# Reordered contraction in the last input slab with an early split of the transposed p, plus rescheduled x loads and start-up row statistics

A Trainium2 kernel in raw Bass, reviewed for correctness before it was run.

## The reference

~~~python
import jax, jax.numpy as jnp
from jax import lax
import numpy as np
D_MODEL = 2048
BATCH = 1
SEQ = 1024
DEPTH = 1
D_MIX = D_MODEL
D_HGRN = D_MIX // 2
D_GLA = D_MIX - D_HGRN
HGRN_DK = 128
HGRN_HEADS = D_HGRN // HGRN_DK
HGRN_DV = D_HGRN // HGRN_HEADS
GLA_HEADS = 4
GLA_DK_TOTAL = D_GLA // 2
GLA_DK = GLA_DK_TOTAL // GLA_HEADS
GLA_DV = D_GLA // GLA_HEADS
GLA_GATE_RANK = 16
GLA_GATE_TAU = 16.0
PLE_DIM = 256
CHUNK = 64
EPS = 1e-6
IN_SPLITS = [D_HGRN, D_HGRN, D_HGRN, D_HGRN,
             GLA_DK_TOTAL, GLA_DK_TOTAL, D_GLA, D_GLA,
             GLA_GATE_RANK]
D_IN = sum(IN_SPLITS)
kernel_name = "hgrn2_gla_parallel_heads_ple"
def rms_norm(x, w):
    xf = x.astype(jnp.float32)
    y = xf * lax.rsqrt(jnp.mean(xf * xf, axis=-1, keepdims=True) + EPS)
    return (y * w.astype(jnp.float32)).astype(x.dtype)
def chunk_gated_linear_attention(q, k, v, log_g, scale):
    B, T, H, dk = q.shape
    dv = v.shape[-1]
    n = T // CHUNK
    def to_chunks(a):
        a = a.astype(jnp.float32).reshape(B, n, CHUNK, H, a.shape[-1])
        return jnp.transpose(a, (1, 0, 3, 2, 4))
    qc, kc, vc, gc = to_chunks(q * scale), to_chunks(k), to_chunks(v), to_chunks(log_g)
    causal = jnp.tril(jnp.ones((CHUNK, CHUNK), dtype=bool))[:, :, None]
    def step(S, inp):
        q_c, k_c, v_c, g_c = inp
        b = jnp.cumsum(g_c, axis=2)
        diff = b[:, :, :, None, :] - b[:, :, None, :, :]
        decay = jnp.where(causal, jnp.exp(jnp.where(causal, diff, 0.0)), 0.0)
        attn = jnp.einsum('bhik,bhjk,bhijk->bhij', q_c, k_c, decay)
        o = (jnp.einsum('bhij,bhjv->bhiv', attn, v_c)
             + jnp.einsum('bhik,bhkv->bhiv', q_c * jnp.exp(b), S))
        b_last = b[:, :, -1:, :]
        S = (jnp.exp(b_last[:, :, 0, :])[..., None] * S
             + jnp.einsum('bhjk,bhjv->bhkv', k_c * jnp.exp(b_last - b), v_c))
        return S, o
    S0 = jnp.zeros((B, H, dk, dv), jnp.float32)
    _, o = lax.scan(step, S0, (qc, kc, vc, gc))
    return jnp.transpose(o, (1, 0, 3, 2, 4)).reshape(B, T, H, dv)
def head_readout(o, norm_w, gate, n_heads, dv, dtype):
    B, T = o.shape[:2]
    o = rms_norm(o, norm_w.reshape(n_heads, dv))
    g = jax.nn.silu(gate.astype(jnp.float32)).reshape(B, T, n_heads, dv)
    return (o * g).reshape(B, T, n_heads * dv).astype(dtype)
def setup_inputs(seed: int = 0) -> dict:
    key = jax.random.key(seed)
    ks = jax.random.split(key, 16)
    f32 = jnp.float32
    nrm = lambda k, shape, s: (jax.random.normal(k, shape, f32) * s)
    gain = lambda k, shape: 1.0 + 0.02 * jax.random.normal(k, shape, f32)
    return {
        "x": jax.random.normal(ks[0], (BATCH, SEQ, D_MODEL), f32),
        "p": jax.random.normal(ks[1], (DEPTH, BATCH, SEQ, PLE_DIM), f32),
        "norm_mix_w": gain(ks[2], (DEPTH, D_MODEL)),
        "w_in": nrm(ks[3], (DEPTH, D_MODEL, D_IN), D_MODEL ** -0.5),
        "hgrn_lb": nrm(ks[4], (DEPTH + 1, D_HGRN), 0.1),
        "gla_gate_w2": nrm(ks[5], (DEPTH, GLA_GATE_RANK, GLA_DK_TOTAL), GLA_GATE_RANK ** -0.5),
        "gla_gate_b": nrm(ks[6], (DEPTH, GLA_DK_TOTAL), 0.01),
        "hgrn_norm_w": gain(ks[7], (DEPTH, D_HGRN)),
        "gla_norm_w": gain(ks[8], (DEPTH, D_GLA)),
        "w_out": nrm(ks[9], (DEPTH, D_MIX, D_MODEL), D_MIX ** -0.5),
        "ple_proj": nrm(ks[10], (DEPTH, PLE_DIM, D_MODEL), PLE_DIM ** -0.5),
        "ple_norm_w": gain(ks[11], (DEPTH, D_MODEL)),
        "ple_gate_norm_w": gain(ks[12], (DEPTH, D_MODEL)),
        "ple_gate_w": nrm(ks[13], (DEPTH, D_MODEL, D_MODEL), D_MODEL ** -0.5),
        "ple_gate_b": nrm(ks[14], (DEPTH, D_MODEL), 0.01),
        "final_norm_w": gain(ks[15], (D_MODEL,)),
    }
def reference(x, p, norm_mix_w, w_in, hgrn_lb, gla_gate_w2, gla_gate_b, hgrn_norm_w,
              gla_norm_w, w_out, ple_proj, ple_norm_w, ple_gate_norm_w, ple_gate_w,
              ple_gate_b, final_norm_w):
    B, T, _ = x.shape
    dtype = x.dtype
    lb_all = jnp.cumsum(jax.nn.softmax(hgrn_lb.astype(jnp.float32), axis=0), axis=0)
    offsets = np.cumsum(IN_SPLITS)[:-1].tolist()
    h = x
    for i in range(DEPTH):
        u = rms_norm(h, norm_mix_w[i])
        proj = u @ w_in[i]
        hq, hf, hi, hz, gq, gk, gv, gz, glr = jnp.split(proj, offsets, axis=-1)
        lb = lb_all[i]
        f = lb + (1.0 - lb) * jax.nn.sigmoid(hf.astype(jnp.float32))
        hshape = (B, T, HGRN_HEADS, HGRN_DK)
        o_h = chunk_gated_linear_attention(
            jax.nn.silu(hq.astype(jnp.float32)).reshape(hshape),
            (1.0 - f).reshape(hshape),
            hi.reshape(B, T, HGRN_HEADS, HGRN_DV),
            jnp.log(f).reshape(hshape),
            HGRN_DK ** -0.5)
        y_h = head_readout(o_h, hgrn_norm_w[i], hz, HGRN_HEADS, HGRN_DV, dtype)
        gate_logit = glr.astype(jnp.float32) @ gla_gate_w2[i].astype(jnp.float32) + gla_gate_b[i]
        log_a = jax.nn.log_sigmoid(gate_logit) / GLA_GATE_TAU
        gshape = (B, T, GLA_HEADS, GLA_DK)
        o_g = chunk_gated_linear_attention(
            gq.reshape(gshape), gk.reshape(gshape),
            gv.reshape(B, T, GLA_HEADS, GLA_DV), log_a.reshape(gshape),
            GLA_DK ** -0.5)
        y_g = head_readout(o_g, gla_norm_w[i], gz, GLA_HEADS, GLA_DV, dtype)
        y = jnp.concatenate([y_h, y_g], axis=-1) @ w_out[i]
        h = h + y.astype(dtype)
        e = rms_norm(p[i] @ ple_proj[i], ple_norm_w[i])
        gate = jax.nn.sigmoid(rms_norm(h, ple_gate_norm_w[i]) @ ple_gate_w[i] + ple_gate_b[i])
        h = h + (gate * e).astype(dtype)
    return rms_norm(h, final_norm_w)
_drawn_inputs = setup_inputs
def setup_inputs(seed=0):
    import zlib
    import numpy as np
    out = dict(_drawn_inputs(seed))
    spreads = {}
    factors = {'norm_mix_w': 3.28,
     'hgrn_lb': 8.0,
     'gla_gate_b': 30.002,
     'hgrn_norm_w': 86.989,
     'gla_norm_w': 91.462,
     'ple_norm_w': 200.0,
     'ple_gate_norm_w': 64.0,
     'ple_gate_b': 200.0,
     'final_norm_w': 20.712}
    for name, (base, spread) in spreads.items():
        noise = np.random.default_rng([zlib.crc32(name.encode()), seed]).standard_normal(out[name].shape)
        drawn = base * np.exp(spread * noise) if base else spread * noise
        out[name] = __import__('jax').numpy.asarray(drawn.astype(out[name].dtype))
    for name, factor in factors.items():
        out[name] = (out[name] * factor).astype(out[name].dtype)
    return out
~~~

## The kernel before

This version passed the check below.

Parts that the change does not touch are left out, as marked.

~~~python
from contextlib import ExitStack
import numpy as np
import concourse.bass as bass
from concourse import mybir
F32 = mybir.dt.float32
F32R = mybir.dt.float32r
U8 = mybir.dt.uint8
ALU = mybir.AluOpType
ACT = mybir.ActivationFunctionType
AX = mybir.AxisListType
P = 128
SEQ, D = 1024, 2048
KT = D // P
HALVES = 2
TH = SEQ // HALVES
C = 128
NC_ = TH // C
LEVELS = 7
NH, NG = 8, 4
HEADS = NH + NG
PLE = 256
RANK = 16
EPS = 1e-6
SCALE = float(P) ** -0.5
TAU = 16.0
LN_MIN = 1e-19
D_H = D // 2
SLABS_H, SLABS_G = 4, 6
I_SLABS = NH * SLABS_H + NG * SLABS_G
E_SLABS, E_TILES = 2, KT
O_SLAB = I_SLABS + E_SLABS
G_SLAB = O_SLAB + KT
SLABS = G_SLAB + KT
E_TILE = I_SLABS
O_TILE = E_TILE + E_TILES
G_TILE = O_TILE + KT
TILES = G_TILE + KT
assert SLABS % 2 == 0 and TILES % 2 == 0
SIGS = 3 * HEADS + KT
SIGMOIDS = 3 * NH + 2 * NG + KT
# ... lines 41 to 71 left out
def build(nc, x, p, slabs, w_glr, w2, vec, lb_rows, masks, restart, ident_d, out, e_scratch):
    with ExitStack() as ctx:
        def sb(name, shape, dt=F32):
            return ctx.enter_context(nc.sbuf_tensor(name, shape, dt))
        def sem(name):
            return ctx.enter_context(nc.semaphore(name))
# ... lines 78 to 144 left out
        def bank(name):
            return ctx.enter_context(nc.psum_tensor(name, [P, 512], F32))
# ... lines 147 to 196 left out
        act_steps, vec_steps = sem("act_steps"), sem("vec_steps")
        def tile_done(h, o):
            return h * TILES + (o + 3)
        def out_copied(h, n):
            if h < HALVES - 1:
                return ft_copied, h * 16 + (n + 1)
            return (ft_copied_act, n // 2 + 1) if n % 2 else (ft_copied, h * 16 + (n // 2 + 1))
        def tile_free(h, half_no):
            return h * (TILES // 2) + (half_no + 2)
        block = ctx.enter_context(nc.Block())
        @block.sync
        def _(sp):
            for t in range(3):
                sp.dma_start(x_in[:, t, :], x[0, t]).then_inc(x_loaded[t], 16)
            sp.dma_start(x_in[:, 3, 0:D // 2], x[0, 3][:, 0:D // 2]).then_inc(x_loaded[3], 16)
            sp.dma_start(x_in[:, 3, D // 2:D], x[0, 3][:, D // 2:D]).then_inc(x_end_loaded, 16)
            for dst, src in ((ident[:, :], ident_d), (vecs[:, :], vec)):
                sp.dma_start(dst, src).then_inc(first_loaded, 16)
            def load_constants():
                for dst, src in ((lb_sb[:, :, :], lb_rows), (w2_sb[0:2 * RANK, :], w2),
                                 (mask_f32, masks), (restart_sb[:, :], restart)):
                    sp.dma_start(dst, src).then_inc(const_loaded, 16)
                sp.dma_start(glr_raw, w_glr).then_inc(glrw_loaded, 16)
            def load_slab(h, s, first=False):
                g = h * SLABS + s
                for j in range(2):
                    if not first:
                        sp.wait_ge(w_lo_ready, g * 2 + (j + 1))
                    sp.dma_start(w_raw[j][:, :], slabs[bass.ds(s, 1), j, :, :].rearrange("o p n -> (o p) n")
                                 ).then_inc(raw_loaded[j], 16)
            def store_out(h, n):
                sp.wait_ge(*out_copied(h, n))
                sp.dma_start(out[h, n // 4][:, n % 4 * 512:(n % 4 + 1) * 512], stage[n % 4]).then_inc(out_stored[n % 4], 16)
            for h in range(HALVES):
                first_slabs = 5
# ... lines 232 to 238 left out
                with sp.Fori(first_slabs, I_SLABS) as s:
                    load_slab(h, s)
                sp.wait_ge(ontr_ready, h * HEADS + (HEADS - 1))
                sp.dma_start(p_raw.rearrange("p (t n) -> p t n", t=4), p[h]).then_inc(p_loaded, 16)
                load_slab(h, I_SLABS)
                load_slab(h, I_SLABS + 1)
                def store_e(e):
                    sp.wait_ge(acc_free[e % 2], tile_free(h, (E_TILE + e) // 2))
                    sp.dma_start(e_scratch[e], e_buf[e % 2]).then_inc(e_stored[e % 2], 16)
                for e in range(E_TILES):
                    store_e(e)
                    if e == 3:
                        load_slab(h, O_SLAB)
                for u in range(2):
                    sp.wait_ge(e_stored[u], h * 128 + 128)
                def load_x_block(c, par, wait):
                    if wait:
                        sp.wait_ge(xbt_ready, h * KT + (c - 1))
                    sp.dma_start(x_blk[par].rearrange("p (t n) -> p t n", t=4),
                                 x[h].rearrange("t p d -> p t d")[:, :, bass.ds(c * P, P)]).then_inc(xb_loaded[par], 16)
                load_x_block(0, 0, False)
                load_x_block(1, 1, False)
                load_slab(h, O_SLAB + 1)
                load_slab(h, O_SLAB + 2)
                with sp.Fori(0, (KT - 2) // 2) as i:
                    for par in range(2):
                        load_x_block(i * 2 + (2 + par), par, True)
                        load_slab(h, i * 2 + (O_SLAB + 3 + par))
                sp.wait_ge(h_added, h * KT + KT)
                def load_e(c, par, wait):
                    if wait:
                        sp.wait_ge(e_used, h * KT + (c - 1))
                    sp.dma_start(e_in[par], e_scratch[bass.ds(c, 1), :, :].rearrange("o p n -> (o p) n")
                                 ).then_inc(e_loaded[par], 16)
                load_e(0, 0, False)
                load_e(1, 1, False)
                load_slab(h, G_SLAB + 1)
                if h < HALVES - 1:
                    for t in range(4):
                        sp.dma_start(x_in[:, t, :], x[h + 1, t]).then_inc(x_loaded[t], 16)
                with sp.Fori(0, (KT - 2) // 2) as i:
                    for par in range(2):
                        load_slab(h, i * 2 + (G_SLAB + 2 + par))
                        load_e(i * 2 + (2 + par), par, True)
            for n in range(16):
                store_out(HALVES - 1, n)
            for u in range(4):
                sp.wait_ge(out_stored[u], HALVES * 64 + 16)
        @block.gpsimd
        def _(pool):
            for s, credit in ((out_stored[0], 16), (out_stored[1], 16), (out_stored[2], 16), (out_stored[3], 16),
                              (w_lo_ready, 2), (acc_ready, 2), (acc_free[0], 1), (acc_free[1], 1), (xt_copied, 2),
                              (ls_ready, 1), (o_copied, 1), (y_ready, 1), (masked, 2)):
                pool.sem_inc(s, credit)
            with pool.Fori(0, HALVES * SLABS // 2) as i:
                for par in range(2):
                    for j in range(2):
                        pool.wait_ge(w_hi_ready, i * 4 + (2 * par + j + 1))
                        nc.gpsimd.tensor_tensor(w_lo[par][:, j, :], w_raw[j][:, :],
                                                w_hi[par][:, j, :].bitcast(F32), ALU.subtract
                                                ).then_inc(w_lo_ready, 1)
        @block.tensor
        def _(pe):
            def passes(ps, lhs_hi, lhs_lo, rhs_hi, rhs_lo, start, stop):
                nc.tensor.matmul(ps, lhs_lo, rhs_hi, start=start, stop=False)
                nc.tensor.matmul(ps, lhs_hi, rhs_lo, start=False, stop=False)
                return nc.tensor.matmul(ps, lhs_hi, rhs_hi, start=False, stop=stop)
            def slab(h, s, par, half_no, hooks=None, act_from=None, last_use=False):
                hooks = hooks or {}
                pe.wait_ge(acc_free[par], h * (TILES // 2) + (half_no + 1))
                g = h * SLABS + s
                for k in range(KT):
                    if k % 8 == 0:
                        pe.wait_ge(w_hi_ready, g * 2 + (k // 8 + 1))
                        pe.wait_ge(w_lo_ready, g * 2 + (k // 8 + 3))
                    if act_from is not None:
                        pe.wait_ge(act_hi_ready, h * (3 * KT) + (act_from + k + 1))
                        pe.wait_ge(act_lo_ready, h * (3 * KT) + (act_from + k + 1))
                    cols = slice((k % 8) * P, (k % 8 + 1) * P)
                    last = passes(acc[par][:, :], w_hi[par][:, k // 8, cols], w_lo[par][:, k // 8, cols],
                                  act_hi[:, k, :], act_lo[:, k, :], k == 0, k == KT - 1)
                    if k == KT - 1:
                        last.then_inc(acc_ready, 1)
                    elif last_use and k % 4 == 3:
                        last.then_inc(act_free, 1)
                    if k in hooks:
                        hooks[k]()
            def v_transpose(R, nb, h, half_no):
                pe.wait_ge(glrt_ready, h + 1)
                pe.wait_ge(acc_free[nb - 1], tile_free(h, half_no))
                pe.wait_ge(y_ready, R + 1)
                for vb in range(nb):
                    for c in range(NC_):
                        last = nc.tensor.transpose((tr_ps, ms_ps)[vb][:, c * P:(c + 1) * P],
                                                   v_feat[:, vb * TH + c * C:vb * TH + (c + 1) * C], ident[:, :])
                last.then_inc(vtr_ready, 1)
            def k_transpose(R):
                pe.wait_ge(kt_ready, R + 1)
                pe.wait_ge(v_ready, R + 1)
                for c in range(NC_):
                    last = nc.tensor.transpose(tr_ps[:, c * P:(c + 1) * P], kt[:, c * C:(c + 1) * C], ident[:, :])
                last.then_inc(kttr_ready, 1)
# ... lines 341 to 364 left out
            def readout(R, nb):
# ... lines 366 to 373 left out
                last.then_inc(o_ready, 1)
            def o_transpose(R, nb, logit_no=None):
                pe.wait_ge(on_ready, R + 1)
                if logit_no is not None:
# ... lines 378 to 383 left out
            def gate_logits(R, m):
                pe.wait_ge(dg_ready, R)
                pe.wait_ge(hv_ready, R + 1)
                nc.tensor.matmul(ms_ps[:, :], w2_now[0:2 * RANK, :], glr_t[0:2 * RANK, :],
                                 start=True, stop=True).then_inc(logit_ready, 1)
            def levels(R, ls):
                return {k: (lambda l=l: level(R, l)) for k, l in ls}
            def hgrn_iteration(h, n, rec, first_hooks=None):
                r0 = h * HEADS + n
                hooks = first_hooks or [{}, {}, {}, {}]
                if rec:
                    R = r0 - 1
# ... lines 396 to 403 left out
            def gla_iteration(h, m, rec_nb, last=False):
                r0 = h * HEADS + (m + NH)
                R = r0 - 1
                hooks = [{7: lambda: k_transpose(R), 15: lambda: state_update(R, rec_nb)},
                         levels(R, ((2, 0), (6, 1), (10, 2), (14, 3))),
                         levels(R, ((2, 4), (6, 5), (10, 6))),
                         {1: lambda: gate_logits(r0, m), 7: lambda: readout(R, rec_nb)},
                         {13: lambda: o_transpose(R, rec_nb, (h * SIGS + (m * 3 + (3 * NH + 2))))}, {}]
                def own_v():
                    v_transpose(r0, 2, h, m * 3 + NH * SLABS_H // 2)
                if last:
                    hooks[4][11] = hooks[4].pop(13)
                    hooks[4].update(levels(r0, ((14, 0),)))
                    hooks[5] = levels(r0, ((3, 1), (6, 2), (10, 3), (13, 4)))
                    hooks[5][1] = own_v
                    hooks[5][5] = lambda: k_transpose(r0)
                    hooks[5][8] = lambda: state_update(r0, 2)
                    hooks[5][14] = lambda: transpose_p(h, r0)
                else:
                    hooks[5][11] = own_v
                for j in range(SLABS_G):
                    slab(h, m * SLABS_G + (NH * SLABS_H + j), j % 2,
                         m * 3 + (NH * SLABS_H // 2 + j // 2), hooks[j], last_use=last and j == SLABS_G - 1)
            def transpose_p(h, R):
                pe.wait_ge(p_loaded, h * 16 + 16)
                pe.wait_ge(ktpos_ready, R + 1)
                pe.wait_ge(dg_ready, R + 1)
                for k in range(2):
                    for t in range(4):
                        last = nc.tensor.transpose((tr_ps, ms_ps)[k][:, t * P:(t + 1) * P],
                                                   p_raw[:, t * PLE + k * P:t * PLE + (k + 1) * P], ident[:, :])
                    last.then_inc(ptr_ready, 1)
            pe.wait_ge(first_loaded, 16 * 2)
            pe.wait_ge(const_ready, 1)
            ring = [lv_ps[0], lv_ps[1], so_ps[0], so_ps[1], tr_ps]
            def transpose_x(h, k):
                if k >= len(ring):
                    pe.wait_ge(act_lo_ready, h * (3 * KT) + (k - len(ring) + 1))
# ... lines 442 to 472 left out
            for h in range(HALVES):
# ... lines 474 to 488 left out
                R = h * HEADS + (HEADS - 1)
                pe.wait_ge(pT_hi, h * 2 + 2)
                pe.wait_ge(pT_lo, h * 2 + 2)
                hooks = {1: lambda: level(R, 5), 4: lambda: level(R, 6), 7: lambda: readout(R, 2)}
                for e in range(E_TILES):
                    s, par, o = I_SLABS + e // 8, e % 2, E_TILE + e
                    if e % 8 == 0:
                        pe.wait_ge(w_hi_ready, (h * SLABS + s) * 2 + 2)
                        pe.wait_ge(w_lo_ready, (h * SLABS + s) * 2 + 4)
                    pe.wait_ge(acc_free[par], h * (TILES // 2) + (o // 2 + 1))
                    cols = slice((e % 8) * P, (e % 8 + 1) * P)
                    for k in range(2):
                        last = passes(acc[par][:, :], w_hi[s % 2][:, k, cols], w_lo[s % 2][:, k, cols],
                                      act_hi[:, KT - 2 + k, :], act_lo[:, KT - 2 + k, :], k == 0, k == 1)
                    last.then_inc(acc_ready, 1)
                    if e in hooks:
                        hooks[e]()
                def e_rows():
                    pe.wait_ge(y_ready, h * HEADS + (HEADS + 1))
                    pe.wait_ge(e_added, h * E_TILES + E_TILES)
                    nc.tensor.matmul(ms_ps[:, :], ones[:, :], sq_sum[:, :], start=True, stop=True).then_inc(rows_ready, 1)
                def o_pair(i, first=False, last=False):
                    for par in range(2):
                        c = i * 2 + par
# ... lines 513 to 530 left out
                o_pair(KT // 2 - 1, last=True)
                def g_pair(i, first=False, last=False):
                    for par in range(2):
                        hooks = {}
                        if first and par == 0:
                            def h_rows():
                                pe.wait_ge(h_added, h * KT + KT)
                                pe.wait_ge(xt_copied, h * KT + (KT + 2))
                                nc.tensor.matmul(ms_ps[:, :], ones[:, :], sq_sum[:, :], start=True,
                                                 stop=True).then_inc(rows_ready, 1)
                            hooks = {11: h_rows}
                        if last and par == 1 and h < HALVES - 1:
# ... lines 543 to 548 left out
                g_pair(KT // 2 - 1, last=True)
            pe.wait_ge(g2_ready, (HALVES - 1) * KT + 12)
            for n in range(3):
                transpose_out(HALVES - 1, n)
# ... lines 553 to 556 left out
        def _(act):
            st = Steps(act, act_steps, lambda: nc.scalar.copy(act_dummy[:, :], vecs[:, 0:1]))
            A = nc.scalar.activation
            act.preload_act_table_set("natural_log_exp_and_others")
            def split_weights(h, s, par, prev_tile, js=(0, 1)):
                act.wait_ge(acc_ready, h * TILES + (prev_tile + 3))
                g = h * SLABS + s
                for j in js:
                    act.wait_ge(raw_loaded[j], g * 16 + 16)
                    nc.scalar.copy(w_hi[par][:, j, :], w_raw[j][:, :]).then_inc(w_hi_ready, 1)
            def softplus(h, no, src, ready_sem, ready_val, bias=None):
                act.wait_ge(ready_sem, ready_val)
                act.wait_ge(ls_ready, h * SIGS + (no + 1))
                st.mark(A(t1, src, ACT.Abs) if bias is None else A(t1, src, ACT.Abs, bias=bias))
                st.wait()
                st.mark(A(t1, t1, ACT.Exp, scale=-1.0))
                st.wait()
                A(t1, t1, ACT.Ln, bias=1.0).then_inc(sp_ready, 1)
            def sigmoid(h, no):
                act.wait_ge(ls_ready, h * SIGS + (no + 2))
                A(t2, t2, ACT.Exp).then_inc(sig_ready, 1)
            def wait_act_free(h, stage_no, k):
                if k % 4 == 0:
                    if k < 12:
                        act.wait_ge(act_free, h * 9 + stage_no * 3 + (k // 4 + 1))
                    else:
                        act.wait_ge(acc_ready, tile_done(h, (E_TILE, G_TILE, TILES)[stage_no] - 1))
            def y_high(h, k):
                wait_act_free(h, 0, k)
                nc.scalar.copy(act_hi[:, k, :], feat[:, k, :]).then_inc(act_hi_ready, 1)
            def rec_decays(R):
                act.wait_ge(kt_arg, R + 1)
                A(kt, kt, ACT.Exp).then_inc(kt_exp, 1)
                A(qb, b_t, ACT.Exp).then_inc(qb_exp, 1)
                A(e_last, b_t[:, C - 1:TH:C], ACT.Exp).then_inc(elast_ready, 1)
            def rec_level(R, l):
                act.wait_ge(lv_arg, R * LEVELS + (l + 1))
                A(x_lv[l % 2], x_lv[l % 2], ACT.Exp).then_inc(lv_exp, 1)
            def k_copy(R):
                act.wait_ge(kttr_ready, R + 1)
                nc.scalar.copy(kt_pos, tr_ps[:, :]).then_inc(ktpos_ready, 1)
                act.wait_ge(dgps_ready, R + 1)
                nc.scalar.copy(diag, ms_ps[:, 0:NC_]).then_inc(dg_ready, 1)
            def v_copy_feat(h, o, par, vb):
                act.wait_ge(acc_ready, tile_done(h, o))
                A(v_feat[:, vb * TH:(vb + 1) * TH], acc[par][:, :], ACT.Copy).then_inc(acc_free[par], 1)
            def v_copy(R, nb):
                act.wait_ge(vtr_ready, R + 1)
                v = v_pos[:, 0:NC_ * nb * P].rearrange("p (c b n) -> p c b n", b=nb, n=P)
                for vb in range(nb):
                    ins = nc.scalar.copy(v[:, :, vb, :], (tr_ps, ms_ps)[vb][:, :].rearrange("p (c n) -> p c n", n=P))
                    ins.then_inc(v_ready, 1) if vb == nb - 1 else st.mark(ins)
            def o_squares(R, nb):
                act.wait_ge(o_copied, R + 2)
                for c in range(NC_):
                    ins = A(junk[:, c * nb * P:(c + 1) * nb * P], on_pos[:, c * nb * P:(c + 1) * nb * P],
                            ACT.Square, accum_out=o_ss[:, c:c + 1])
                    ins.then_inc(oss_ready, 1) if c == NC_ - 1 else st.mark(ins)
                act.wait_ge(ovar_ready, R + 1)
                st.mark(A(o_tmp, o_var, ACT.Ln))
# ... lines 617 to 623 left out
            def hgrn_iteration(h, n):
                r0 = h * HEADS + n
                R = r0 - 1
# ... lines 627 to 649 left out
            def gla_iteration(h, m, rec_nb, last=False):
                r0 = h * HEADS + (m + NH)
                R = r0 - 1
# ... lines 653 to 676 left out
                    rec_level(r0, 0)
                    rec_level(r0, 1)
                    rec_level(r0, 2)
                    v_copy(r0, 2)
                split_weights(h, s + 6, 0, s + 4)
                if last:
                    rec_level(r0, 3)
                    k_copy(r0)
                softplus(h, sg + 1, acc[0][:, :], acc_ready, tile_done(h, s + 4))
                sigmoid(h, sg + 1)
                if last:
                    act.wait_ge(y_ready, r0 + 1)
                    for k in range(4):
                        y_high(h, k)
                    rec_level(r0, 4)
                    for k in range(4, 12):
                        y_high(h, k)
                else:
                    v_copy(r0, 2)
            ring = [lv_ps[0], lv_ps[1], so_ps[0], so_ps[1], tr_ps]
            def x_square(c, last):
                st.wait()
                ins = A(ms_ps[:, :], work[:, bass.ds(c, 1), :].rearrange("p o n -> p (o n)"), ACT.Square,
                        accum_out=x_ss[:, bass.ds(c, 1)])
                ins.then_inc(xss_ready, 1) if last else st.mark(ins)
            def x_rsqrt(no, ts=slice(0, 4)):
                act.wait_ge(xvar_ready, no + 1)
                st.mark(A(x_tmp[:, ts], x_var[:, ts], ACT.Ln))
                st.wait()
                A(x_r[:, ts], x_tmp[:, ts], ACT.Exp, scale=-0.5).then_inc(xy0_ready, 1)
            def g_gate(h, i, par):
                no = i * 2 + (3 * HEADS + par)
                softplus(h, no, g_t, g_arg, h * KT + (i * 2 + par + 1))
                sigmoid(h, no)
                act.wait_ge(g2_sum, h * KT + (i * 2 + par + 1))
                A(t1, g_t, ACT.Square).then_inc(g2_sq, 1)
            def f_rsqrt(h):
                act.wait_ge(fvar_ready, h + 1)
                st.mark(A(f_tmp, f_var, ACT.Ln))
                st.wait()
                A(f_r, f_tmp, ACT.Exp, scale=-0.5).then_inc(fy0_ready, 1)
            for t in range(4):
                act.wait_ge(x_loaded[t], 16)
                for a in range(4):
                    if (t, a) == (3, 2):
                        act.wait_ge(x_end_loaded, 16)
                    x_square(t * 4 + a, a == 3)
                x_rsqrt(t, slice(t, t + 1))
            split_weights(0, 0, 0, -2)
            act.wait_ge(first_loaded, 16 * 2)
            st.fresh()
            for h in range(HALVES):
                for k in range(KT):
                    if h:
                        wait_act_free(h - 1, 2, k)
                    act.wait_ge(xt_ready, h * KT + (k + 1))
                    A(act_hi[:, k, :], ring[k % 5][:, :], ACT.Copy, scale=nmix[:, k:k + 1]).then_inc(act_hi_ready, 1)
                split_weights(h, 1, 1, -1)
                if h == 0:
                    act.wait_ge(glrw_loaded, 16)
                    nc.scalar.copy(glr_w[:, :, 0:RANK], glr_raw.rearrange("p (k n) -> p k n", n=RANK)
                                   ).then_inc(glrw_hi, 1)
                    act.wait_ge(lb_arg, 1)
# ... lines 740 to 746 left out
                act.wait_ge(glr_ready, h + 1)
                nc.scalar.copy(glr_t[0:2 * RANK, :], ms_ps[0:2 * RANK, :]).then_inc(glrt_ready, 1)
                split_weights(h, 3, 1, 1)
                f_gate(h, 0)
                split_weights(h, 4, 0, 2)
                softplus(h, 1, acc[0][:, :], acc_ready, tile_done(h, 2))
                sigmoid(h, 1)
                v_copy(h * HEADS, 1)
                st.fresh()
                with act.Fori(1, NH) as n:
                    hgrn_iteration(h, n)
                    st.fresh()
                gla_iteration(h, 0, 1)
                st.fresh()
                with act.Fori(1, NG - 1) as m:
                    gla_iteration(h, m, 2)
                    st.fresh()
                gla_iteration(h, NG - 1, 2, last=True)
                st.fresh()
                R = h * HEADS + (HEADS - 1)
                sg = 3 * HEADS - 1
                for k in range(2):
                    act.wait_ge(ptr_ready, h * 2 + (k + 1))
                    act.wait_ge(acc_ready, tile_done(h, I_SLABS - 1))
                    nc.scalar.copy(act_hi[:, KT - 2 + k, :], (tr_ps, ms_ps)[k][:, :]).then_inc(pT_hi, 1)
                rec_level(R, 5)
                for e in range(E_TILES):
                    par = e % 2
                    act.wait_ge(acc_ready, tile_done(h, E_TILE + e))
                    if e >= 2:
                        act.wait_ge(e_stored[par], h * 128 + 16 * (e // 2))
                        act.wait_ge(e_added, h * E_TILES + (e - 1))
                    A(sq_e[par], acc[par][:, :], ACT.Square).then_inc(e_sq, 1)
                    nc.scalar.copy(e_buf[par], acc[par][:, :]).then_inc(acc_free[par], 1)
                    if e == 0:
                        rec_level(R, 6)
                    if e in (1, 2):
                        split_weights(h, I_SLABS + 1, 1, I_SLABS - 1, (e - 1,))
                    if e == 3:
                        softplus(h, sg, z_last, acc_free[1], tile_free(h, (I_SLABS - 1) // 2))
# ... lines 787 to 793 left out
                st.fresh()
                act.wait_ge(y_ready, h * HEADS + (HEADS + 1))
                act.wait_ge(acc_ready, tile_done(h, O_TILE - 1))
                for k in range(KT - 2, KT):
                    nc.scalar.copy(act_hi[:, k, :], feat[:, k, :]).then_inc(act_hi_ready, 1)
                rv = h * 2 + 1
                act.wait_ge(rvar_ready, rv)
# ... lines 801 to 804 left out
                def o_tile(i, par):
                    c = i * 2 + par
                    act.wait_ge(xbt_ready, h * KT + (c + 1))
                    nc.scalar.copy(xt_sb[par], (tr_ps, ms_ps)[par][:, :]).then_inc(xt_copied, 1)
                def h_square(i, par):
                    act.wait_ge(acc_free[par], tile_free(h, i + O_TILE // 2))
                    A((t1, t2)[par], h_sb[par], ACT.Square).then_inc(h_sq, 1)
                def o_split(i, par):
                    split_weights(h, i * 2 + (O_SLAB + 1 + par), 1 - par, i * 2 + (O_TILE - 1 + par))
                def split_h(k):
                    wait_act_free(h, 1, k)
                    act.wait_ge(h1_ready, h * KT + min(k + 1, KT))
                    A(act_hi[:, k, :], feat[:, k, :], ACT.Copy, scale=pgn[:, k:k + 1]).then_inc(act_hi_ready, 1)
                with act.Fori(0, KT // 2 - 1) as i:
                    for par in range(2):
# ... lines 820 to 842 left out
                more = h < HALVES - 1
                def g_pair(i, squares=False, last_squares=False):
                    for par in range(2):
                        g_split(*((i, 1) if par == 0 else (i + 1, 0)))
# ... lines 847 to 853 left out
                if more:
                    for t in range(4):
                        act.wait_ge(x_loaded[t], (h + 1) * 16 + 16)
                with act.Fori(2, 5) as i:
                    g_pair(i, more)
# ... lines 859 to 870 left out
            for n in range(1, 16, 2):
                act.wait_ge(ft_ready, (HALVES - 1) * 16 + (n + 1))
                act.wait_ge(out_stored[n % 4], (HALVES - 1) * 64 + (16 * (n // 4) + 16))
                A(stage[n % 4], ring[n % 4][:, :], ACT.Copy, scale=f_r[:, n // 4:n // 4 + 1]).then_inc(ft_copied_act, 1)
        @block.vector
        def _(vec_e):
# ... lines 877 to 891 left out
            def silu(h, sig_no, dst, src, scale, par):
                vec_e.wait_ge(sig_ready, h * SIGMOIDS + (sig_no + 1))
                v.scalar_tensor_tensor(out=dst, in0=src, scalar=scale, in1=t2, op0=ALU.mult, op1=ALU.mult
                                       ).then_inc(acc_free[par], 1)
            def rec_begin(R):
                b3 = b_t.rearrange("p (c n) -> p c n", n=C)
# ... lines 898 to 931 left out
            def state_chain(R, nb, state):
# ... lines 933 to 936 left out
                for c in range(NC_):
# ... lines 938 to 940 left out
                    ins = v.scalar_tensor_tensor(out=dst, in0=s_in[:, c * w:(c + 1) * w], scalar=e_last[:, c:c + 1],
                                                 in1=ps, op0=ALU.mult, op1=ALU.add)
                    st.mark(ins) if c < NC_ - 1 else ins.then_inc(s_ready, 1)
            def o_copy(R, nb):
                w = nb * P
                vec_e.wait_ge(o_ready, R + 1)
                vec_e.wait_ge(dg_ready, R + 1)
                for c in range(NC_):
                    ps = so_ps[(c * nb) // NC_][:, (c * nb) % NC_ * P:((c * nb) % NC_ + nb) * P]
                    ins = v.scalar_tensor_tensor(out=on_pos[:, c * w:(c + 1) * w], in0=v_pos[:, c * w:(c + 1) * w],
                                                 scalar=diag[:, c:c + 1], in1=ps, op0=ALU.mult, op1=ALU.add)
                    st.mark(ins) if c < NC_ - 1 else ins.then_inc(o_copied, 1)
            def o_norm(R, nb):
                w = nb * P
# ... lines 955 to 1031 left out
            def f_factors(h):
                vec_e.wait_ge(fsum_ready, h + 1)
                v.tensor_scalar(f_var, ms_ps[:, 0:4], 1.0 / D, EPS, ALU.mult, ALU.add).then_inc(fvar_ready, 1)
                vec_e.wait_ge(fy0_ready, h + 1)
                st.mark(newton(f_r, f_r, f_var, f_tmp))
# ... lines 1037 to 1055 left out
            def hgrn_iteration(h, n):
                r0 = h * HEADS + n
                R = r0 - 1
# ... lines 1059 to 1077 left out
            def gla_iteration(h, m, rec_nb, last=False):
                r0 = h * HEADS + (m + NH)
                R = r0 - 1
# ... lines 1081 to 1089 left out
                vec_e.wait_ge(lv_in, R * LEVELS + LEVELS)
                vec_e.wait_ge(acc_ready, tile_done(h, s + 2))
                v.tensor_copy(k_t, acc[0][:, :]).then_inc(acc_free[0], 1)
                for l in (LEVELS - 2, LEVELS - 1):
                    mask_level(R, l)
# ... lines 1095 to 1102 left out
                st.mark(v.tensor_scalar(b_t, b_t, 1.0 / TAU, None, ALU.mult))
                vec_e.wait_ge(acc_ready, tile_done(h, s + 3))
                v.tensor_scalar(q_t, acc[1][:, :], SCALE, None, ALU.mult).then_inc(acc_free[1], 1)
                o_copy(R, rec_nb)
                o_norm(R, rec_nb)
                if last:
                    vec_e.wait_ge(acc_free[1], tile_free(h, half + 1))
                    rec_begin(r0)
                    decayed(r0)
# ... lines 1112 to 1119 left out
                log_sigmoid(h, sg + 1, acc[0][:, :])
                vec_e.wait_ge(y_ready, R + 2)
                silu(h, sig, zs[:, 0:TH], acc[0][:, :], 1.0, 0)
                vec_e.wait_ge(acc_free[0], tile_free(h, half + 2))
                if last:
                    for k in range(4):
# ... lines 1126 to 1163 left out
            for h in range(HALVES):
# ... lines 1165 to 1188 left out
                    for s in out_stored:
                        vec_e.wait_ge(s, h * 64 + 16)
                rec_begin(h * HEADS)
                st.fresh()
                with vec_e.Fori(1, NH) as n:
                    hgrn_iteration(h, n)
                    st.fresh()
                gla_iteration(h, 0, 1)
                st.fresh()
                with vec_e.Fori(1, NG - 1) as m:
                    gla_iteration(h, m, 2)
                    st.fresh()
                gla_iteration(h, NG - 1, 2, last=True)
                R = h * HEADS + (HEADS - 1)
                st.mark(v.tensor_copy(hv_rec[:, 0:3], hv_now[:, 0:3]))
                vec_e.wait_ge(acc_ready, tile_done(h, I_SLABS - 1))
                vec_e.wait_ge(y_ready, R + 1)
                v.tensor_copy(z_last, acc[1][:, :]).then_inc(acc_free[1], 1)
                for k in range(2):
                    vec_e.wait_ge(pT_hi, h * 2 + (k + 1))
                    v.tensor_tensor(act_lo[:, KT - 2 + k, :], (tr_ps, ms_ps)[k][:, :],
                                    act_hi[:, KT - 2 + k, :].bitcast(F32), ALU.subtract).then_inc(pT_lo, 1)
                next_level(R, 3)
                st.mark(v.memset(sq_sum[:, :], 0.0))
                for e in range(E_TILES):
                    vec_e.wait_ge(e_sq, h * E_TILES + (e + 1))
                    if e:
                        vec_e.wait_ge(e_added, h * E_TILES + e)
                    else:
                        st.wait()
                    v.tensor_tensor(sq_sum[:, :], sq_sum[:, :], sq_e[e % 2], ALU.add).then_inc(e_added, 1)
                    if e == 0:
                        next_level(R, 4)
                    if e in (2, 5):
                        mask_level(R, LEVELS - 2 + (e == 5))
                    if e == 3:
                        log_sigmoid(h, 3 * HEADS - 1, z_last)
                    if e == 4:
# ... lines 1227 to 1237 left out
                def row_factors(no, dst):
                    vec_e.wait_ge(rows_ready, no)
                    v.tensor_scalar(t1, ms_ps[:, :], 1.0 / D, EPS, ALU.mult, ALU.add).then_inc(rvar_ready, 1)
                    st.mark(v.memset(sq_sum[:, :], 0.0))
                    vec_e.wait_ge(ry0_ready, no)
# ... lines 1243 to 1246 left out
                def h_tile(i, par):
                    c = i * 2 + par
                    vec_e.wait_ge(acc_ready, tile_done(h, c + O_TILE))
                    vec_e.wait_ge(xt_copied, h * KT + (c + 3))
                    v.tensor_tensor(h_sb[par], acc[par][:, :], xt_sb[par], ALU.add).then_inc(acc_free[par], 1)
                    vec_e.wait_ge(acc_free[par], tile_free(h, i + O_TILE // 2))
                    v.tensor_copy(feat[:, bass.ds(c, 1), :].rearrange("p o n -> p (o n)"), h_sb[par]
                                  ).then_inc(h1_ready, 1)
# ... lines 1255 to 1302 left out
def kernel(**inputs):
# ... lines 1304 to 1339 left out
    aps = [nc.dram_tensor(f"in_{k}", v.shape, mybir.dt.from_np(v.dtype), kind="ExternalInput").ap() for k, v in arrays.items()]
    out = nc.dram_tensor("out", (HALVES, 4, P, D), F32, kind="ExternalOutput").ap()
    e_scratch = nc.dram_tensor("e_scratch", (E_TILES, P, TH), F32, kind="Internal").ap()
# ... lines 1343 to 1346 left out
~~~

## The change

The last input slab of each half now contracts blocks 14 and 15 first. Their activation slots are then free early, so the transposed p can be written and split into them before the slab ends and the PLE tiles can start sooner. The x loads for the next half are interleaved with the first gate slabs, so that they no longer delay those slabs. At start-up, each row group's inverse root is taken after the first square of the next group, which hides the round trip to the vector engine.

~~~diff
--- before.py
+++ after.py
@@ -272,12 +272,14 @@
                                  ).then_inc(e_loaded[par], 16)
                 load_e(0, 0, False)
                 load_e(1, 1, False)
                 load_slab(h, G_SLAB + 1)
-                if h < HALVES - 1:
-                    for t in range(4):
-                        sp.dma_start(x_in[:, t, :], x[h + 1, t]).then_inc(x_loaded[t], 16)
-                with sp.Fori(0, (KT - 2) // 2) as i:
+                for c in range(2, 6):
+                    load_slab(h, G_SLAB + c)
+                    load_e(c, c % 2, True)
+                    if h < HALVES - 1:
+                        sp.dma_start(x_in[:, c - 2, :], x[h + 1, c - 2]).then_inc(x_loaded[c - 2], 16)
+                with sp.Fori(2, (KT - 2) // 2) as i:
                     for par in range(2):
                         load_slab(h, i * 2 + (G_SLAB + 2 + par))
                         load_e(i * 2 + (2 + par), par, True)
             for n in range(16):
@@ -302,28 +304,31 @@
             def passes(ps, lhs_hi, lhs_lo, rhs_hi, rhs_lo, start, stop):
                 nc.tensor.matmul(ps, lhs_lo, rhs_hi, start=start, stop=False)
                 nc.tensor.matmul(ps, lhs_hi, rhs_lo, start=False, stop=False)
                 return nc.tensor.matmul(ps, lhs_hi, rhs_hi, start=False, stop=stop)
-            def slab(h, s, par, half_no, hooks=None, act_from=None, last_use=False):
+            def slab(h, s, par, half_no, hooks=None, act_from=None, last_use=False,
+                     ends_first=False):
                 hooks = hooks or {}
                 pe.wait_ge(acc_free[par], h * (TILES // 2) + (half_no + 1))
                 g = h * SLABS + s
-                for k in range(KT):
-                    if k % 8 == 0:
-                        pe.wait_ge(w_hi_ready, g * 2 + (k // 8 + 1))
-                        pe.wait_ge(w_lo_ready, g * 2 + (k // 8 + 3))
+                order = [KT - 2, KT - 1] + list(range(KT - 2)) if ends_first else list(range(KT))
+                for step, k in enumerate(order):
+                    if step % 8 == 0:
+                        half = 1 if ends_first else step // 8
+                        pe.wait_ge(w_hi_ready, g * 2 + (half + 1))
+                        pe.wait_ge(w_lo_ready, g * 2 + (half + 3))
                     if act_from is not None:
                         pe.wait_ge(act_hi_ready, h * (3 * KT) + (act_from + k + 1))
                         pe.wait_ge(act_lo_ready, h * (3 * KT) + (act_from + k + 1))
                     cols = slice((k % 8) * P, (k % 8 + 1) * P)
                     last = passes(acc[par][:, :], w_hi[par][:, k // 8, cols], w_lo[par][:, k // 8, cols],
-                                  act_hi[:, k, :], act_lo[:, k, :], k == 0, k == KT - 1)
-                    if k == KT - 1:
+                                  act_hi[:, k, :], act_lo[:, k, :], step == 0, step == KT - 1)
+                    if step == KT - 1:
                         last.then_inc(acc_ready, 1)
                     elif last_use and k % 4 == 3:
                         last.then_inc(act_free, 1)
-                    if k in hooks:
-                        hooks[k]()
+                    if step in hooks:
+                        hooks[step]()
             def v_transpose(R, nb, h, half_no):
                 pe.wait_ge(glrt_ready, h + 1)
                 pe.wait_ge(acc_free[nb - 1], tile_free(h, half_no))
                 pe.wait_ge(y_ready, R + 1)
@@ -417,14 +422,15 @@
                     hooks[5] = levels(r0, ((3, 1), (6, 2), (10, 3), (13, 4)))
                     hooks[5][1] = own_v
                     hooks[5][5] = lambda: k_transpose(r0)
                     hooks[5][8] = lambda: state_update(r0, 2)
-                    hooks[5][14] = lambda: transpose_p(h, r0)
+                    hooks[5][11] = lambda: transpose_p(h, r0)
                 else:
                     hooks[5][11] = own_v
                 for j in range(SLABS_G):
                     slab(h, m * SLABS_G + (NH * SLABS_H + j), j % 2,
-                         m * 3 + (NH * SLABS_H // 2 + j // 2), hooks[j], last_use=last and j == SLABS_G - 1)
+                         m * 3 + (NH * SLABS_H // 2 + j // 2), hooks[j],
+                         last_use=last and j == SLABS_G - 1, ends_first=last and j == SLABS_G - 1)
             def transpose_p(h, R):
                 pe.wait_ge(p_loaded, h * 16 + 16)
                 pe.wait_ge(ktpos_ready, R + 1)
                 pe.wait_ge(dg_ready, R + 1)
@@ -577,11 +583,16 @@
                 A(t2, t2, ACT.Exp).then_inc(sig_ready, 1)
             def wait_act_free(h, stage_no, k):
                 if k % 4 == 0:
                     if k < 12:
-                        act.wait_ge(act_free, h * 9 + stage_no * 3 + (k // 4 + 1))
+                        act.wait_ge(act_free, h * 10 + stage_no * 3 + (k // 4 + 2))
                     else:
                         act.wait_ge(acc_ready, tile_done(h, (E_TILE, G_TILE, TILES)[stage_no] - 1))
+            def p_high(h):
+                act.wait_ge(act_free, h * 10 + 1)
+                for k in range(2):
+                    act.wait_ge(ptr_ready, h * 2 + (k + 1))
+                    nc.scalar.copy(act_hi[:, KT - 2 + k, :], (tr_ps, ms_ps)[k][:, :]).then_inc(pT_hi, 1)
             def y_high(h, k):
                 wait_act_free(h, 0, k)
                 nc.scalar.copy(act_hi[:, k, :], feat[:, k, :]).then_inc(act_hi_ready, 1)
             def rec_decays(R):
@@ -688,9 +699,12 @@
                     act.wait_ge(y_ready, r0 + 1)
                     for k in range(4):
                         y_high(h, k)
                     rec_level(r0, 4)
-                    for k in range(4, 12):
+                    for k in range(4, 8):
+                        y_high(h, k)
+                    p_high(h)
+                    for k in range(8, 12):
                         y_high(h, k)
                 else:
                     v_copy(r0, 2)
             ring = [lv_ps[0], lv_ps[1], so_ps[0], so_ps[1], tr_ps]
@@ -720,9 +734,11 @@
                 for a in range(4):
                     if (t, a) == (3, 2):
                         act.wait_ge(x_end_loaded, 16)
                     x_square(t * 4 + a, a == 3)
-                x_rsqrt(t, slice(t, t + 1))
+                    if a == 0 and t:
+                        x_rsqrt(t - 1, slice(t - 1, t))
+            x_rsqrt(3, slice(3, 4))
             split_weights(0, 0, 0, -2)
             act.wait_ge(first_loaded, 16 * 2)
             st.fresh()
             for h in range(HALVES):
@@ -764,12 +780,8 @@
                 gla_iteration(h, NG - 1, 2, last=True)
                 st.fresh()
                 R = h * HEADS + (HEADS - 1)
                 sg = 3 * HEADS - 1
-                for k in range(2):
-                    act.wait_ge(ptr_ready, h * 2 + (k + 1))
-                    act.wait_ge(acc_ready, tile_done(h, I_SLABS - 1))
-                    nc.scalar.copy(act_hi[:, KT - 2 + k, :], (tr_ps, ms_ps)[k][:, :]).then_inc(pT_hi, 1)
                 rec_level(R, 5)
                 for e in range(E_TILES):
                     par = e % 2
                     act.wait_ge(acc_ready, tile_done(h, E_TILE + e))
@@ -1200,15 +1212,15 @@
                     st.fresh()
                 gla_iteration(h, NG - 1, 2, last=True)
                 R = h * HEADS + (HEADS - 1)
                 st.mark(v.tensor_copy(hv_rec[:, 0:3], hv_now[:, 0:3]))
-                vec_e.wait_ge(acc_ready, tile_done(h, I_SLABS - 1))
-                vec_e.wait_ge(y_ready, R + 1)
-                v.tensor_copy(z_last, acc[1][:, :]).then_inc(acc_free[1], 1)
                 for k in range(2):
                     vec_e.wait_ge(pT_hi, h * 2 + (k + 1))
                     v.tensor_tensor(act_lo[:, KT - 2 + k, :], (tr_ps, ms_ps)[k][:, :],
                                     act_hi[:, KT - 2 + k, :].bitcast(F32), ALU.subtract).then_inc(pT_lo, 1)
+                vec_e.wait_ge(acc_ready, tile_done(h, I_SLABS - 1))
+                vec_e.wait_ge(y_ready, R + 1)
+                v.tensor_copy(z_last, acc[1][:, :]).then_inc(acc_free[1], 1)
                 next_level(R, 3)
                 st.mark(v.memset(sq_sum[:, :], 0.0))
                 for e in range(E_TILES):
                     vec_e.wait_ge(e_sq, h * E_TILES + (e + 1))
~~~

## The check

The check is the build for the chip, then a run in the instruction-level simulator with its race detector on. The run must end, and the outputs must be finite and agree with the reference within bounds. The ways it can end:

A. it passes
B. a data race: two accesses to the same memory (SBUF, PSUM or DRAM) that nothing orders, a PSUM bank conflict among them
C. a semaphore race: a wait that different increments can meet, or an increment or clear that is not ordered with a wait and can change what the wait sees
D. deadlock or hang: instructions wait on each other for ever, whether the build finds the cycle, the simulator stops, or the run times out
E. NaN or inf turns up in an output or on the way
F. wrong values: finite, but they differ from the reference by more than the check allows
G. a read of memory that was never written or still holds another tile's data, or an access out of bounds
H. the build refuses the kernel: no space, an operand or instruction that the hardware rules do not allow, or a check of the builder such as low-precision accumulation
I. the chip stops the program with an error

## The review, before the run

**`act_free` counts.** With `ends_first` the order is 14, 15, 0..13. The increment at `k % 4 == 3` fires at steps 1 (k=15), 5 (k=3), 9 (k=7) and 13 (k=11). Step 15 (k=13) takes `acc_ready`. That gives 4+3+3 = 10 per half.
- `p_high` waits for `h*10+1`.
- Stage 0 waits for +2, +3, +4; stage 1 begins at +5; stage 2 at +8.
- All agree with the increments, and k=12 still waits on `acc_ready`.

**`act_hi`/`act_lo` 14 and 15.** PE reads them at steps 0 and 1 and increments at step 1. ACT then writes hi, and the vector engine writes lo after `pT_hi`. PE waits for `pT_hi` and `pT_lo` before the PLE tiles. Safe.

**Accumulation and weights.** Start and stop follow `step`, so exactly one start and one stop are issued. At step 0 `half = 1` waits for both weight halves, so every later read is covered.

**`tr_ps`/`ms_ps` at step 11.** `transpose_p` keeps its waits on `ktpos_ready` and `dg_ready`. `k_copy` precedes `rec_level(r0, 4)` on ACT, so the diagonal matmul cannot sit in level 4. Levels 5 and 6 already ran after `transpose_p` in the passing version.

**Deadlock around `p_high`.** `rec_level(r0, 4)` comes before it, so level 4 at step 13 does not wait on it. `y_high(4)` needs step 9, ahead of level 3 at step 10. `y_high(8)` needs the step 13 matmul, which precedes that step's hook. Moving `z_last` after the `pT_lo` loop only delays the release of `acc[1]`, which PLE tile 1 waits for. No cycle found.

**Sync queue.** The unrolled c = 2..5 followed by `Fori(2, 7)` covers slabs G+2..G+15 and e tiles 2..15 once each. `x_loaded[3]` now follows slab G+5 and e tile 5. Slab G+5 needs the low part of G+4, and e tile 5 needs tile 3 used. ACT should supply both in gate pairs 0 and 1, before it waits for x; part of that body is not shown. The x writes only move later, so earlier readers stay ordered.

**Start-up squares: the place of least trust.** Every `x_square` writes the same throwaway output, `ms_ps[:, :]`. It begins with `st.wait()`, and only the non-last squares are marked: `ins.then_inc(xss_ready, 1) if last else st.mark(ins)`.

In the old order, `x_rsqrt(t)` stood between square 3 of one group and square 0 of the next. Its `act.wait_ge(xvar_ready, no + 1)` closed the chain square → `xss_ready` → vector → `xvar_ready` → ACT.

In the new order, `x_square(4)` comes right after `x_square(3)`. The marks so far are squares 0, 1 and 2, so by the visible use of the tracker `st.wait()` asks for 3. Nothing makes ACT wait for square 3, which raised only `xss_ready`. The wait on `x_loaded[1]` is a DMA event and does not order it. Squares 3 and 4 therefore both write all of `ms_ps` with no semaphore between them. The same holds for 7→8 and 11→12.

Does an in-order queue excuse this? The kernel suggests not. The `st.wait()` in `x_square` has no visible data dependence to serve: the input comes from DMA and the `x_ss` columns differ, so the repeated write of `ms_ps` is its evident purpose. `o_squares` avoids the wait by giving each square its own slice of `junk`. The Trainium skill's VectorE page likewise says that same-engine program order is not a completion fence, there for read after write.

The values would be right, since the result in `ms_ps` is discarded and `x_ss` is separate. Only the race detector would object. What remains open is whether it reports write after write on one engine, and the hidden body of `Steps`.

**Numerics.** The fp32 summation order changes in one slab, which is negligible.

Chances: A 0.27, B 0.60, C 0.03, D 0.06, E 0.005, F 0.015, G 0.01, H 0.005, I 0.005.

Forecast: B

## The result

The version failed with a data race.

~~~text
RaceCondition: Single-core race (core 0)
WRITE(ms) without proper synchronization with prior op WRITE(ms) which is Activation instruction #4, but this WRITE is only synchronized with Activation instructions through #3.
Prior Instruction I-7162 : ACT Activation wait:S[act_steps]>=3 out=[dt.float32@ms_set:[[512, 128], [1, 512]], dt.float32@small_set+3:[[64, 128], [1, 1]]] in=[dt.float32@work_set+1536:[[11264, 128], [1, 512]], 0, 1, 0] func=ActivationFunctionType.Square  update:S[xss_ready]++1
Current Instruction I-7165 : ACT Activation wait:S[act_steps]>=3 out=[dt.float32@ms_set:[[512, 128], [1, 512]], dt.float32@small_set+4:[[64, 128], [1, 1]]] in=[dt.float32@work_set+2048:[[11264, 128], [1, 512]], 0, 1, 0] func=ActivationFunctionType.Square  update:S[act_steps]++1
~~~

## The repair

A later version passed the same check. Against the failing version:

~~~diff
--- before.py
+++ after.py
@@ -728,18 +728,20 @@
                 act.wait_ge(fvar_ready, h + 1)
                 st.mark(A(f_tmp, f_var, ACT.Ln))
                 st.wait()
                 A(f_r, f_tmp, ACT.Exp, scale=-0.5).then_inc(fy0_ready, 1)
             for t in range(4):
                 act.wait_ge(x_loaded[t], 16)
                 for a in range(4):
                     if (t, a) == (3, 2):
                         act.wait_ge(x_end_loaded, 16)
+                    if a == 0 and t:
+                        act.wait_ge(xss_ready, t)
                     x_square(t * 4 + a, a == 3)
                     if a == 0 and t:
                         x_rsqrt(t - 1, slice(t - 1, t))
             x_rsqrt(3, slice(3, 4))
             split_weights(0, 0, 0, -2)
             act.wait_ge(first_loaded, 16 * 2)
             st.fresh()
             for h in range(HALVES):
                 for k in range(KT):
~~~

## Why

**The fault.** It lies in the start-up loop of the scalar engine. The change took the call `x_rsqrt(t, slice(t, t + 1))` from the end of each trip over `t`. It put `x_rsqrt(t - 1, slice(t - 1, t))` after the first square of the next trip.

Every `x_square` writes the same throwaway output, `ms_ps[:, :]`. It begins with `st.wait()`, and it ends with `ins.then_inc(xss_ready, 1) if last else st.mark(ins)`. The tracker therefore counts squares 0, 1 and 2 of a group, but not the group's last square, which raises only `xss_ready`.

**Before the change.** After square 3 came `x_rsqrt(0, …)`, whose first line is `act.wait_ge(xvar_ready, no + 1)`. The vector engine's side of this hand-over is left out above. The earlier version passed, which fits the chain square 3 → `xss_ready` → vector engine → `xvar_ready` → scalar engine. That wait also ordered square 3 before square 4, although its visible purpose was to deliver `x_var`.

**After the change, trip by trip.**
1. In trip t = 0, squares 0, 1 and 2 are marked, so `act_steps` will reach 3. Square 3 waits for `act_steps` >= 3 and then raises `xss_ready`.
2. In trip t = 1, a = 0, the engine waits for `x_loaded[1]`, a DMA event, and calls `x_square(4, False)`. No new mark has been made, so its `st.wait()` again asks for 3.
3. Squares 3 and 4 both write all 512 columns of `ms_ps`, and no semaphore orders them.

**The message agrees.** The prior instruction reads `work_set+1536`, which is 3 × 512, and writes statistics column `small_set+3`, so it is square 3. It updates `xss_ready`. The current one reads `work_set+2048`, which is 4 × 512, and writes column `small_set+4`, so it is square 4. Both wait for `S[act_steps]>=3`. "Activation instruction #4" is square 3, and "through #3" is the three marked squares.

The same gap stands at squares 7→8 and 11→12. In trip t = 1, `x_rsqrt(0, …)` waits for a result of group 0, which says nothing of square 7. The tool reported only the first pair; the other two are read from the code and were not seen in a run.

**The repair.** It adds two lines before the square: `if a == 0 and t:` and `act.wait_ge(xss_ready, t)`. Only the last square of each group raises `xss_ready` in the printed code. A value of t therefore means that the last squares of groups 0 to t − 1 have completed. The wait covers all three seams, at t = 1, 2 and 3.

This is a cure: the missing completion order is now in the program. It keeps the new placement of `x_rsqrt`, so the vector engine's round trip can still overlap the first square of the next group. The cost is one wait per seam, three in all, on the scalar engine's own square.

**What has nothing to do with it.** The repair's other lines are context. The reordered last slab, the new `act_free` arithmetic, `p_high`, the moved `z_last` copy and the interleaved x loads all stay as they were. The later version passed with them.

**What is not settled.** The bodies of `Steps` and of the vector engine's statistics code are left out. The printed waits of 3 confirm the tracker's behaviour only at this seam.

## On a chip

Probably only the checker objects. By the shown code the squares written to `ms_ps` are thrown away and each sum goes to its own `x_ss` column, so the order of the two writes changes no result. The Trainium skill's PSUM page describes bank collisions between two different engines, and between TensorE writes from different row tiles; here both writes come from ScalarE, and no chip run is shown.

## The review in hindsight

The review was right in both the letter and the place. The deciding step was to count the marks at the seam between two groups: "The marks so far are squares 0, 1 and 2, so by the visible use of the tracker `st.wait()` asks for 3." The tool printed exactly that wait on both instructions.

It also saw that the old `xvar_ready` wait had carried a second ordering besides its data, and that the DMA wait on `x_loaded[1]` did not replace it. It left open whether the detector reports write after write on one engine. The run settles that it does, in this form.

The parts it called safe, such as the 10 `act_free` increments per half and the deadlock check around `p_high`, stand unchanged in the version that passed.

## What to carry to other kernels

When a wait is moved to a later point, list everything it ordered and not only the data it was written for: a round trip through another engine may also order two writes to a scratch buffer. With a step counter, check which instructions raise it, because one that raises another semaphore is invisible to the counter's wait as long as no new mark has been made after it. That nobody reads an output is no exemption: here the race detector reported two unordered writes to such an output, both from ScalarE.
